# Hybrid layer with convolution, linear recurrence and a routed expert mixture

A Trainium2 kernel in Tile, and a series of changes to it. Each change is traced through the code, then its result is given.

The prologue normalises and modulates the tokens, runs a convolution branch and a recurrent branch, and projects them back into the residual `x1`. Routing then leaves each token's slot number per expert in `posm` and its weight in `gate`. The expert loop covers `e` from 0 to 30: TensorE multiplies gathered tokens by weights streamed through the `wide` tiles, ScalarE and VectorE apply the gating, and pairs of experts share one `yy` and one transposed selection `st` that scatters them into `x1`. The last expert runs after the loop in column cuts that `TAIL` interleaves with the final normalisation, and `rest` covers tokens beyond `CAP`. Tiles come from tagged pools in SBUF and PSUM, and the framework derives the waits between engines from the tracked reads and writes of those tiles.

## The inputs

The reference program's inputs, by name, type and shape:

~~~text
x: float32 [1, 256, 1024]
c: float32 [1, 1024]
ctx: float32 [1, 256, 1024]
c_ctx: float32 [1024]
w_ada: float32 [1, 1024, 6144]
b_ada: float32 [1, 6144]
norm1_g: float32 [1, 1024]
norm2_g: float32 [1, 1024]
w_in: float32 [1, 1024, 2048]
conv_dw: float32 [1, 31, 512]
conv_b: float32 [1, 512]
conv_ln_g: float32 [1, 512]
conv_ln_b: float32 [1, 512]
lru_conv_w: float32 [1, 4, 512]
lru_conv_b: float32 [1, 512]
lru_wa: float32 [1, 2, 8, 64, 64]
lru_ba: float32 [1, 2, 512]
lru_wx: float32 [1, 2, 8, 64, 64]
lru_bx: float32 [1, 2, 512]
lru_lam: float32 [1, 2, 512]
w_out: float32 [1, 1024, 1024]
router_wg: float32 [1, 1024, 4]
router_bg: float32 [1, 4]
router_we: float32 [1, 1024, 4, 8]
router_be: float32 [1, 4, 8]
w1: float32 [1, 32, 1024, 1024]
w3: float32 [1, 32, 1024, 1024]
w2: float32 [1, 32, 1024, 1024]
final_g: float32 [1024]
~~~

## The kernel

This version passes the check below. Parts that the changes do not touch are left out, as marked.

~~~python
from contextlib import ExitStack
import concourse.bass as bass
import concourse.tile as tile
from concourse import mybir
from concourse._compat import with_exitstack
F32 = mybir.dt.float32
F32R = mybir.dt.float32r
I32 = mybir.dt.int32
U32 = mybir.dt.uint32
AF = mybir.ActivationFunctionType
OP = mybir.AluOpType
AX = mybir.AxisListType
D = 1024
T = 256
E = 32
CAP = 64
EPS = 1e-6
NEG = -1.0e30
SLOTS = 17
WIDE = 9
WORDER = (0, 7, 5, 2, 1, 6, 4, 3, 8)
SP = 384
TAIL = "p0 p1 s0 f0 p2 s1 f1 p3 s2 f2 s3 f3"
CUTS = ((0, 256), (256, 256), (512, 256), (768, 256))
ORDER = """
# ... lines 26 to 35 left out
VTAPS = (31, 0, 9, 31)
PC = (0, 3)
SIDE = (1, 2,)
HI, LO = "SS", "GG"
SQ = ("SGGG", "SSSS")
LNSQ = "SGSG"
XC = ("VS", "SV")
WH, WL = "SSVV", "VVGV"
MH, ML = "GGGGGSSG", "GVGVGVGG"
GL = ("GG", "GG")
OS = "0010"
ZH, ZL = "SSSS", "GGGG"
FN = "VS"
COLS = {}
# ... lines 50 to 54 left out
NSP = _n
@with_exitstack
def hybrid_layer(ctx: ExitStack, tc: tile.TileContext, sp_d, x_d, c_d, bada_d, rb_d, fg_d, gw_d,
                 wada_d, win_d, wout_d, w1_d, w3_d, w2_d, out_d):
    nc = tc.nc
    V, S, G, P = nc.vector, nc.scalar, nc.gpsimd, nc.tensor
    dma = nc.sync.dma_start
    const = ctx.enter_context(tc.tile_pool(name="const", bufs=1))
    ohp = ctx.enter_context(tc.tile_pool(name="ohp", bufs=1))
    xgp = ctx.enter_context(tc.tile_pool(name="xgp", bufs=2))
    pro = ExitStack()
    wp = pro.enter_context(tc.tile_pool(name="wp", bufs=SLOTS))
    tmp = pro.enter_context(tc.tile_pool(name="tmp", bufs=2))
    big = pro.enter_context(tc.tile_pool(name="big", bufs=1))
    psp = ctx.enter_context(tc.tile_pool(name="psp", bufs=8, space=bass.MemoryType.PSUM))
    def bank():
        return psp.tile([128, 512], F32, name="bank")
    def slot():
        return wp.tile([128, 2048], F32, name="slot")
    def xgt():
        return xgp.tile([128, 2048], F32, name="xg")
    ctx.enter_context(tc.manual_schedule())
    x1 = const.tile([128, 2, D], F32, name="x1")
    sp = big.tile([128, NSP], F32, name="sp")
# ... lines 79 to 84 left out
    bada = big.tile([48, 128], F32, name="bada")
    nc.scalar.dma_start(bada, bada_d)
    rb = const.tile([1, 36], F32, name="rb")
    nc.scalar.dma_start(rb, rb_d)
    def col(name, i=None, n=1):
        a, b = COLS[name]
        return sp[:, a:b] if i is None else sp[:, a + i:a + i + n]
    xn = const.tile([128, 2, D], F32, name="xn")
    jp = xn[:, 0, 0:128]
    G.iota(jp, pattern=[[1, 128]], base=0, channel_multiplier=-1, allow_small_or_imprecise_dtypes=True)
    ident = const.tile([128, 128], F32, name="ident")
    V.tensor_scalar(ident, jp, 0.0, None, OP.is_equal)
    tri = const.tile([128, 128], F32, name="tri")
    V.tensor_scalar(tri, jp, 0.0, None, OP.is_gt)
    ones = const.tile([128, 128], F32, name="ones")
    V.memset(ones, 1.0)
    iota2 = const.tile([128, 128], F32, name="iota2")
    G.iota(iota2, pattern=[[1, 128]], base=1, channel_multiplier=0, allow_small_or_imprecise_dtypes=True)
    iota1 = iota2[:, 0:CAP]
    iota_e = const.tile([128, E], F32, name="iota_e")
    G.iota(iota_e, pattern=[[1, E]], base=0, channel_multiplier=0, allow_small_or_imprecise_dtypes=True)
    iota_g = const.tile([128, E], F32, name="iota_g")
    G.iota(iota_g, pattern=[[1, 4], [0, 8]], base=0, channel_multiplier=0, allow_small_or_imprecise_dtypes=True)
    lgs = []
    for t in range(2):
        lg = const.tile([128, 40], F32, name=f"lg{t}")
        V.memset(lg[:, 32:40], NEG)
        lgs.append(lg)
    half = const.tile([128, 4], F32, name="half")
    V.memset(half, -0.5)
    def t512():
        return tmp.tile([128, 512], F32, name="t512", bufs=7)
    g2bc = const.tile([128, D], F32, name="g2bc")
    fgbc = const.tile([128, D], F32, name="fgbc")
    g1bc = fgbc
    cbs = [g2bc[:, ct * 376:(ct + 1) * 376].rearrange("p (r t) -> p r t", r=4) for ct in range(2)]
    cbs += [big.tile([128, 4, 94], F32, name=f"cb{ct}") for ct in (2, 3)]
    for cb in cbs:
        G.memset(cb, 0.0)
    def warm(n):
        pw = bank()
        for _ in range(n):
            P.matmul(pw[:, 0:128], ones, ones, start=True, stop=True)
    def rsqrt_pow(ps, n, scale):
        ms = tmp.tile([128, 4], F32, name="ms")
        V.tensor_scalar(ms[:, 0:n], ps[:, 0:n], scale, EPS, OP.mult, OP.add)
        r = tmp.tile([128, 4], F32, name="r")
        G.tensor_tensor(r[:, 0:n], ms[:, 0:n], half[:, 0:n], OP.pow)
        return r
    def rsqrt_rows(r, n):
        pr = bank()
        for c in range(n):
            P.matmul(pr[:, c * 128:(c + 1) * 128], r[:, c:c + 1].to_broadcast([128, 128]), ident,
                     start=True, stop=True)
        return pr
    warm(12)
    xs = [slot().rearrange("p (k t) -> p k t", k=8) for _ in range(2)]
    sums = tmp.tile([128, 4], F32, name="sums")
# ... lines 143 to 157 left out
    silc = big.tile([128, 8, 32], F32, name="silc")
    G.memset(silc, 0.0)
    th = const.tile([128, 16], F32, name="th")
# ... lines 161 to 165 left out
    kh = const.tile([128, 8], F32, name="kh")
    nkh = const.tile([128, 8], F32, name="nkh")
    lw = const.tile([128, 5, 8], F32, name="lw")
# ... lines 169 to 189 left out
    mod_a = const.tile([128, 2, 2, 8], F32, name="mod_a")
    g1s = const.tile([128, 2, 8], F32, name="g1s")
# ... lines 192 to 205 left out
    def load_wz(q):
        w, hi, lo = slot(), slot_r(), slot_r()
        dma(w.rearrange("p (k n) -> p k n", k=2),
            win_d[q * 256:(q + 1) * 256, 0:1024].rearrange("(k p) n -> p k n", p=128))
        wz.append([v.rearrange("p (k n) -> p k n", k=2) for v in (hi, lo)])
        return w, hi, lo
    def ada_rows(pa):
        rows = t512()
        S.copy(rows[:, 0:128], pa[:, 0:128])
        return rows
    def ada_turn(rows):
        pt = bank()
        P.transpose(pt[:, 0:128], rows[:, 0:128], ident)
        return pt
    def ada_h(q, pt):
        ks = slice(q * 2, q * 2 + 2)
        V.tensor_tensor(mod_a.rearrange("p r s k -> p s k r")[:, :, ks],
                        pt[:, 0:128].rearrange("p (s b x) -> p s b x", s=2, b=2)[:, :, :, 0:2],
                        col("bada", 0, 16).rearrange("p (s k) -> p s k", s=2)[:, :, ks, None]
                        .to_broadcast([128, 2, 2, 2]), OP.add)
        for r in range(2):
            V.scalar_tensor_tensor(g1s[:, r, ks], mod_a[:, r, 1, ks], 1.0, col("n1")[:, ks], OP.add, OP.mult)
    def r(a):
        return a.bitcast(F32R)
    def slot_r():
        return r(slot())
    def f(a):
        return a.bitcast(F32)
    xh, xl = ([slot_r().rearrange("p (k t) -> p k t", k=4) for _ in range(2)] for _ in range(2))
    def modulated(k):
        for s in range(2):
            q = slice(s * T, (s + 1) * T)
            h, hi, lo = xs[s][:, k], xh[k // 4][:, k % 4, q], xl[k // 4][:, k % 4, q]
            S.activation(hi, h, AF.Identity, scale=g1s[:, s, k:k + 1], bias=mod_a[:, s, 0, k:k + 1])
            V.tensor_scalar(h, h, g1s[:, s, k:k + 1], mod_a[:, s, 0, k:k + 1], OP.mult, OP.add)
            V.tensor_tensor(lo, h, f(hi), OP.subtract)
    def split_hi(w, hi, lo, en):
        if en is S:
            S.copy(hi, w)
        else:
            en.tensor_copy(hi, w)
    def split_lo(w, hi, lo, en):
        en.tensor_tensor(lo, w, f(hi), OP.subtract)
    def load_win(c0, i):
        w = slot().rearrange("p (k n) -> p k n", k=4)
        dma(w, win_d[i * 512:(i + 1) * 512, c0:c0 + 512].rearrange("(k p) n -> p k n", p=128))
        return w
    def zproj(w, ct, n, ps=None, ks=range(8)):
        if ps is None:
            ps = bank()
        for k in ks:
            P.matmul(ps[:, 0:n], w[k // 4][:, k % 4, ct * 128:(ct + 1) * 128], xs[0][:, k, 0:n],
                     start=k == 0, stop=k == 7)
        return ps
# ... lines 260 to 264 left out
    def vgproj(ct, ks):
        for n, (wi, x) in enumerate(((0, xh), (0, xl), (1, xh))):
            for k in ks:
                for i in range(2):
                    c = i * 512 + ct * 128
                    P.matmul(pvg[ct][:, i * T:(i + 1) * T], wz[k // 2][wi][:, k % 2, c:c + 128],
                             x[k // 4][:, k % 4, 0:T],
                             start=k + i + n == 0, stop=k == 7 and i == 1 and n == 2, skip_group_check=True)
    def prepare(q):
        ada_h(q, pt)
        for k in range(2 * q, 2 * q + 2):
            modulated(k)
# ... lines 277 to 302 left out
    hy = xn.rearrange("p a (b t) -> p (a b) t", b=4)
    ypre, hsum = hy[:, 0:4], hy[:, 4:8]
    pus = {}
    def u_mm(ct):
        pu = pus[ct] = bank()
        for k in range(8):
            hi, lo = (v.rearrange("p (k n) -> p k n", k=4)[:, k % 4, ct * 128:(ct + 1) * 128]
                      for v in wu[k // 4][1:])
            for n, (w, x) in enumerate(((hi, xh), (hi, xl), (lo, xh))):
                P.matmul(pu, w, x[k // 4][:, k % 4], start=k + n == 0, stop=k == 7 and n == 2)
    def u_conv(ct):
        pu = pus.pop(ct)
# ... lines 315 to 322 left out
    def gate_mm(ct, d):
        pa, pi = pgt[ct, d] = bank(), bank()
        for n, ps in enumerate((pa, pi)):
            for h in range(2):
                q = slice(64 * h, 64 * h + 64)
                P.matmul(ps[q, :], gw[q, d * 8 + n * 4 + ct], uc_s[q, ct], start=True, stop=True,
                         tile_position=(64 * h, 64 * h))
    def gate_act(ct, d, sq):
        if d not in lru:
            lru[d] = [slot().rearrange("p (c t) -> p c t", c=4) for _ in range(3)]
        va, vv, vw = lru[d]
        q = d * 4 + ct
        pa, pi = pgt.pop((ct, d))
        tr, a, a2, ti = t512(), va[:, ct], vv[:, ct], vw[:, ct]
        S.activation(tr, pa, AF.Tanh, scale=0.5, bias=hb[:, q:q + 1])
        S.activation(a, tr, AF.Exp, scale=nkh[:, q:q + 1], bias=nkh[:, q:q + 1])
        S.activation(tr, tr, AF.Tanh, scale=kh[:, q:q + 1], bias=kh[:, q:q + 1])
        if sq is S:
            S.activation(a2, a, AF.Square)
        else:
            sq.tensor_tensor(a2, a, a, OP.mult)
        S.activation(ti, pi, AF.Tanh, scale=0.5, bias=hb[:, 8 + q:9 + q])
        tgt[ct, d] = tr
    def gate_v(ct, d):
        va, vv, vw = lru[d]
        V.scalar_tensor_tensor(vv[:, ct], vv[:, ct], 1.0, tgt.pop((ct, d)), OP.add, OP.mult)
        V.scalar_tensor_tensor(vw[:, ct], vw[:, ct], 1.0, uc_s[:, ct], OP.add, OP.mult)
    def root(ct, d):
        S.activation(lru[d][1][:, ct], lru[d][1][:, ct], AF.Sqrt, scale=0.25)
    def scan(ct, d):
        va, vv, vw = lru[d]
        v, w, a = vv[:, ct], vw[:, ct], va[:, ct]
        V.scalar_tensor_tensor(w, v, 0.5e-6, w, OP.max, OP.mult)
        if d == 0:
            V.tensor_tensor_scan(v[:, T:], a[:, T:], w[:, T:], 0.0, OP.mult, OP.add)
            V.tensor_tensor_scan(hsum[:, ct], a[:, 0:T], w[:, 0:T], v[:, 511:512], OP.mult, OP.add)
        else:
            V.tensor_tensor_scan(v[:, ::-1], a[:, ::-1], w[:, ::-1], 0.0, OP.mult, OP.add)
            V.tensor_tensor(hsum[:, ct], hsum[:, ct], v[:, 0:T], OP.add)
    def glu(ct):
        pv, pg = pvg[ct][:, 0:T], pvg[ct][:, T:]
        tg = t512()[:, 0:T]
        S.activation(tg, pg, AF.Tanh, scale=0.5)
        V.scalar_tensor_tensor(cbs[ct][:, :, 15:79], tg.rearrange("p (r t) -> p r t", r=4), 1.0,
                               pv.rearrange("p (r t) -> p r t", r=4), OP.add, OP.mult)
    def rows4(a):
        return a.rearrange("p (r t) -> p r t", r=4)
    yps = {}
    def ypart(ct):
        if ct not in yps:
            b = bank()
            for i, c in enumerate(PC):
                yps[c] = b[:, i * T:(i + 1) * T]
        return yps[ct]
    vtaps = [(ct, j) for ct in range(4) for j in range(VTAPS[ct])]
    staps = [(ct, j) for ct in SIDE for j in range(VTAPS[ct], 31)]
    nring = [0]
    def vtap():
        ct, j = vtaps.pop(0)
        y, x, w = rows4(ypart(ct) if ct in PC else ypre[:, ct]), cbs[ct][:, :, j:j + 64], dwh[:, j * 4 + ct:j * 4 + ct + 1]
        if j == 0:
            V.tensor_scalar(y, x, w, col("convb", ct), OP.mult, OP.add)
        else:
            V.scalar_tensor_tensor(rows4(ypre[:, ct]) if j == 30 else y, x, w, y, OP.mult, OP.add)
    def stap(vec=False):
        ct, j = staps.pop(0)
        n = VTAPS[ct]
        y, x, w = rows4(ypre[:, ct]), cbs[ct][:, :, j:j + 64], dwh[:, j * 4 + ct:j * 4 + ct + 1]
        acc = rows4(g2bc[:, 752:1008]) if n else y
        if j == 0:
            S.activation(acc, x, AF.Identity, scale=w, bias=col("convb", ct))
        elif j == n:
            S.mul(acc, x, w)
        else:
            p = rows4(fgbc[:, nring[0] % 4 * T:(nring[0] % 4 + 1) * T])
            nring[0] += 1
            if vec:
                V.tensor_scalar(p, x, w, None, OP.mult)
            else:
                S.mul(p, x, w)
            G.tensor_tensor(acc, acc, p, OP.add)
        if j == 30 and n:
            (V.tensor_tensor(y, acc, rows4(ypart(ct)), OP.add) if ct in PC else G.tensor_tensor(y, y, acc, OP.add))
    ada = {}
    GATES = {1: (0, 1), 2: (2, 3)}
    asteps = [(g, k) for g in (1, 2) for k in range(8)]
    def ada_step():
        g, k = asteps.pop(0)
        if k == 0:
            ada[g] = bank()
            for j in GATES[g]:
                for m in range(4):
                    c = 16 * g + 4 * j + m
                    P.matmul(ada[g][32 * j:32 * j + 32, m * 128:(m + 1) * 128],
                             ident[0:48, c:c + 1].to_broadcast([48, 32]), bada,
                             start=m == 0, stop=False, skip_group_check=True, tile_position=(0, 32 * j))
        w = slot()
        dma(w, wada_d[k * 128:(k + 1) * 128, g * 2048:(g + 1) * 2048])
        for j in range(4):
            P.matmul(ada[g][32 * j:32 * j + 32, :], silc[:, k, :], w[:, j * 512:(j + 1) * 512],
                     start=k == 0 and j not in GATES[g], stop=k == 7, skip_group_check=True,
                     tile_position=(0, 32 * j))
    g2r = const.tile([128, 512], F32, name="g2r")
    def ada_row(g):
        rows = t512() if g == 1 else g2r
        S.copy(rows, ada[g])
        return rows
    def ada_cols(g, rows):
# ... lines 431 to 433 left out
        m = gs[:, 1] if g == 1 else const.tile([128, 8], F32, name=f"mod{g}")
# ... lines 435 to 439 left out
    def rowbc(dst, rows, j0):
        for j in range(2):
            pr = bank()
            r = 32 * (j0 + j)
            P.matmul(pr, ones[r:r + 1, :], rows[r:r + 1, :], start=True, stop=True, tile_position=(r, 0))
            S.copy(dst[:, j * 512:(j + 1) * 512], pr)
    val = {}
    def load_wl():
        val["wl"] = [load_win(1536, i) for i in range(2)]
    def gelu_mm(ct):
        if ct % 2 == 0:
            val["pgl", ct // 2] = bank()
        zproj(val["wl"], ct, T, val["pgl", ct // 2][:, (ct % 2) * T:(ct % 2 + 1) * T])
    def gelu_act(ct):
        if ("ge", ct // 2) not in val:
            val["ge", ct // 2] = t512()
        S.activation(val["ge", ct // 2][:, (ct % 2) * T:(ct % 2 + 1) * T],
                     val["pgl", ct // 2][:, (ct % 2) * T:(ct % 2 + 1) * T], AF.Gelu_apprx_tanh)
    def lru_out(ct):
        G.tensor_tensor(hsum[:, ct], hsum[:, ct], val["ge", ct // 2][:, (ct % 2) * T:(ct % 2 + 1) * T], OP.mult)
    def mixt(kk, lo):
        if ("mix", kk // 2, lo) not in val:
            val["mix", kk // 2, lo] = r(t512())
        return val["mix", kk // 2, lo][:, (kk % 2) * T:(kk % 2 + 1) * T]
    def mixt_split(kk):
        if OS[kk // 2] == "0":
            return
        src = hy[:, kk]
        w = (src, mixt(kk, False), mixt(kk, True))
        split_hi(*w, engines[MH[kk]])
        split_lo(*w, engines[ML[kk]])
    def ln_mean():
        pm = bank()
        for ct in range(4):
            P.matmul(pm[:, 0:T], ones, ypre[:, ct], start=ct == 0, stop=ct == 3)
        val["mean"] = cbs[2].rearrange("p r t -> p (r t)")[:, 0:T]
        V.tensor_scalar(val["mean"], pm[:, 0:T], 1.0 / 512, None, OP.mult)
    def ln_sub(ct, en):
        V.tensor_tensor(ypre[:, ct], ypre[:, ct], val["mean"], OP.subtract)
        val["sq", ct] = sq = g2bc[:, ct * T:(ct + 1) * T]
        if en is S:
            S.activation(sq, ypre[:, ct], AF.Square)
        else:
            en.tensor_tensor(sq, ypre[:, ct], ypre[:, ct], OP.mult)
    def ln_var():
        pv = bank()
        for ct in range(4):
            for t in range(2):
                P.matmul(pv[:, t:t + 1], val["sq", ct][:, t * 128:(t + 1) * 128], ones[:, 0:1],
                         start=ct + t == 0, stop=ct == 3 and t == 1, skip_group_check=True)
        val["rs"] = rsqrt_pow(pv, 2, 1.0 / 512)
    def ln_rows():
        val["prv"] = rsqrt_rows(val["rs"], 2)
    def ln_out(ct):
        V.tensor_tensor(ypre[:, ct], ypre[:, ct], val["prv"][:, 0:T], OP.mult)
        S.activation(ypre[:, ct], ypre[:, ct], AF.Silu, scale=col("lng", ct), bias=col("lnb", ct))
    gs = const.tile([128, 2, 8], F32, name="gs")
    gsp = const.tile([128, 2, 8], F32, name="gsp")
    g2s = gs[:, 0]
    wr = col("wr").rearrange("p (k n) -> p k n", k=8)
    wrs = big.tile([128, 8, 36], F32, name="wrs")
    cst = const.tile([128, 36], F32, name="cst")
    def row(g):
        val["rows", g] = ada_row(g)
    def cols(g):
        val["mod", g] = ada_cols(g, val["rows", g])
    def g1_rows():
        rowbc(g1bc, val["rows", 1], 0)
    def second():
        G.tensor_scalar(g2s, val["mod", 2], 1.0, None, OP.add)
        G.tensor_tensor(g2s, g2s, col("n2"), OP.mult)
        G.tensor_tensor(wrs, wr, g2s[:, :, None].to_broadcast([128, 8, 36]), OP.mult)
    def quads():
        pt = bank()
        for i in range(4):
            for h in range(4):
                P.matmul(pt[32 * h:32 * h + 32, i * 4:(i + 1) * 4], ident[:, i::4], gs[:, :, h::4],
                         start=i == 0, stop=i == 3, skip_group_check=True, tile_position=(0, 32 * h))
        S.copy(gsp.rearrange("p j (a i) -> p i j a", i=4), pt[:, 0:16].rearrange("p (i j a) -> p i j a", i=4, j=2))
    def router_row():
        pc = bank()
        P.matmul(pc[0:1, 0:36], ones[0:1, 0:1], rb, start=True, stop=False)
        for k in range(8):
            P.matmul(pc[0:1, 0:36], val["mod", 1][:, k:k + 1], wr[:, k], start=False, stop=k == 7)
        val["crow"] = tmp.tile([1, 36], F32, name="crow")
        S.copy(val["crow"], pc[0:1, 0:36])
    def router_rows():
        pc = bank()
        P.matmul(pc[:, 0:36], ones[0:1, :], val["crow"], start=True, stop=True)
        S.copy(cst, pc[:, 0:36])
    wo = {}
    def load_wo(kk):
        wo[kk] = w = slot()
        dma(w.rearrange("p (k n) -> p k n", k=2), wout_d[kk * 128:(kk + 2) * 128, :].rearrange("(k p) n -> p k n", p=128))
    def wo_hi(kk):
        if OS[kk // 2] == "1":
            wo[kk] = (wo[kk], slot_r(), slot_r())
            split_hi(*wo[kk], engines[WH[kk // 2]])
    def wo_lo(kk):
        if OS[kk // 2] == "1":
            split_lo(*wo[kk], engines[WL[kk // 2]])
# ... lines 541 to 556 left out
    msq = const.tile([128, 2, 2], F32, name="msq")
    rstd = const.tile([128, 2], F32, name="rstd")
    posm = const.tile([128, 2, E], F32, name="posm")
    gate = const.tile([128, 2, E], F32, name="gate")
    msk = const.tile([128, 2, E], F32, name="msk")
    def resid(t, h):
        q = slice(h * 512, (h + 1) * 512)
        og = t512()
        V.tensor_tensor(og, po[t, h][0], g1bc[:, q], OP.mult)
        V.tensor_tensor(x1[:, t, q], x1[:, t, q], og, OP.add)
        S.activation(og, x1[:, t, q], AF.Square, accum_out=msq[:, t, h:h + 1])
    xks = {}
    def xtr(t, kq, cp):
        pt = bank()
        for k in range(4):
            c = (kq * 4 + k) * 128
            P.transpose(pt[:, k * 128:(k + 1) * 128], x1[:, t, c:c + 128], ident)
        xk = t512()
        cp(xk, pt)
        xks[t, kq] = xk
    def rms2(t):
        G.tensor_tensor(msq[:, t, 0:1], msq[:, t, 0:1], msq[:, t, 1:2], OP.add)
        G.tensor_scalar(msq[:, t, 0:1], msq[:, t, 0:1], 1.0 / D, EPS, OP.mult, OP.add)
        G.tensor_tensor(rstd[:, t:t + 1], msq[:, t, 0:1], half[:, 0:1], OP.pow)
        for h in range(2):
            S.mul(xn[:, t, h * 512:(h + 1) * 512], x1[:, t, h * 512:(h + 1) * 512], rstd[:, t:t + 1])
    pls = {}
    def rmm(t, kq):
        if kq == 0:
            pls[t] = bank()
        for k in range(kq * 4, kq * 4 + 4):
            P.matmul(pls[t][:, 0:36], xks[t, kq][:, (k % 4) * 128:(k % 4 + 1) * 128], wrs[:, k], start=k == 0,
                     stop=k == 7)
    def topk(t):
        lg, pl = lgs[t], pls[t]
        V.scalar_tensor_tensor(lg[:, 0:36], pl[:, 0:36], rstd[:, t:t + 1], cst, OP.mult, OP.add)
        m8 = tmp.tile([128, 8], F32, name="m8")
        i8 = tmp.tile([128, 8], U32, name="i8")
        f8 = tmp.tile([128, 8], F32, name="f8")
# ... lines 596 to 598 left out
        sc = tmp.tile([128, 8], F32, name="sc")
        pen = tmp.tile([128, E], F32, name="pen")
        V.tensor_scalar(pen, iota_g, f8[:, 0:1], NEG, OP.not_equal, OP.mult)
        V.tensor_tensor(pen, pen, lg[:, 0:32], OP.add)
        n8 = tmp.tile([128, 8], F32, name="n8")
        j8 = tmp.tile([128, 8], U32, name="j8")
        e8 = tmp.tile([128, 8], F32, name="e8")
# ... lines 606 to 608 left out
        m1 = tmp.tile([128, E], F32, name="m1")
# ... lines 610 to 612 left out
    def position(t):
        pp = bank()
        P.matmul(pp[:, 0:E], tri, msk[:, t], start=True, stop=t == 0)
        if t:
            P.matmul(pp[:, 0:E], ones, msk[:, 0], start=False, stop=True)
        V.scalar_tensor_tensor(posm[:, t], pp[:, 0:E], 1.0, msk[:, t], OP.add, OP.mult)
    def gates(t, sc, m8, n8, e8, m1):
        eg = tmp.tile([128, 4], F32, name="eg")
# ... lines 621 to 628 left out
        g0 = tmp.tile([128, E], F32, name="g0")
        V.tensor_scalar(g0, iota_e, e8[:, 0:1], sc[:, 5:6], OP.is_equal, OP.mult)
        V.tensor_tensor(gate[:, t], g0, m1, OP.add)
    def onehot(oh, t, g):
        V.tensor_tensor(oh[:, t], iota1[:, None, :].to_broadcast([128, 4, CAP]),
                        posm[:, t, g * 4:g * 4 + 4, None].to_broadcast([128, 4, CAP]), OP.is_equal)
    xg_s = {}
    def first_split(t):
        for h in range(2):
            q = slice(h * 512, (h + 1) * 512)
            w = (xn[:, t, q], r(t512()), r(t512()))
            xg_s[t, h] = w
            S.mul(w[1], x1[:, t, q], rstd[:, t:t + 1])
            split_lo(*w, engines[GL[t][h]])
    def quad(k):
        return slice(k // 4 * 512 + k % 4, k // 4 * 512 + 512, 4)
    def gather_mm(pg, i, k, oh, t):
        P.matmul(pg[:, i * 256:(i + 1) * 256], xn[:, t, quad(k)],
                 oh[:, t].rearrange("p e s -> p (e s)"), start=t + i == 0, stop=t == 1 and i == 1,
                 skip_group_check=True)
    def gather_out(xg, pg, i, k):
        if i == 0:
            S.activation(xg[:, k], pg[:, i * 256:(i + 1) * 256], AF.Identity, scale=gsp[:, 0, k:k + 1],
                         bias=gsp[:, 1, k:k + 1])
        else:
            V.tensor_scalar(xg[:, k], pg[:, i * 256:(i + 1) * 256], gsp[:, 0, k:k + 1], gsp[:, 1, k:k + 1],
                            OP.mult, OP.add)
    def gather_new(dt=F32):
        return (ohp.tile([128, 2, 4, CAP], dt, name="oh"),
                xgt().rearrange("p (k s) -> p k s", k=8))
    def first_hot(t):
        if t == 0:
            val["gn"], val["xg"] = gather_new(F32R)
        onehot(val["gn"], t, 0)
    def first_mm(t, k):
        if t + k % 2 == 0:
            val["pgs", k // 2] = bank()
        pg, i = val["pgs", k // 2], k % 2
        for n in (1, 2):
            P.matmul(pg[:, i * 256:(i + 1) * 256], xg_s[t, k // 4][n][:, quad(k % 4)],
                     val["gn"][:, t].rearrange("p e s -> p (e s)"), start=t + i == 0 and n == 1,
                     stop=t == 1 and i == 1 and n == 2, skip_group_check=True)
    def first_out(k):
        gather_out(val["xg"], val["pgs", k // 2], k % 2, k)
    def route(t):
        val["r", t] = topk(t)
    steps = dict(v=lambda ct: vgproj(ct, (6, 7)), l=glu, t=vtap, s=stap, i=lambda: stap(True), u=u_mm, c=u_conv, p=gate_mm,
# ... lines 676 to 678 left out
                 C=lambda ct: ln_sub(ct, engines[LNSQ[ct]]), Q=ln_var, R=ln_rows, N=ln_out, r=row, k=cols,
                 g=g1_rows, B=quads, I=wo_hi, J=wo_lo, X=mixt_split, Z=first_split, y=second, x=router_row, j=router_rows, L=load_wo, O=oproj, W=warm,
                 D=resid, Y=rms2, H=lambda t, k: xtr(t, k, S.copy if XC[t][k] == "S" else V.tensor_copy),
                 K=rmm, T=route, P=position, F=first_hot, G=first_mm, U=first_out,
                 A=lambda t: gates(t, *val["r", t]))
# ... lines 684 to 687 left out
    assert not (vtaps or staps or asteps)
    xg = val["xg"]
    sh2 = val["mod", 1]
    pro.close()
    wx = ctx.enter_context(tc.tile_pool(name="wx", bufs=1, reuse_waits="tile"))
    mo = ctx.enter_context(tc.tile_pool(name="mo", bufs=2, reuse_waits="tile"))
    turn = [0]
    def wide():
        n = WORDER[turn[0] % WIDE]
        turn[0] += 1
        return wx.tile([128, 4096], F32, name=f"wide{n}")
    for n in range(WIDE):
        wx.tile([128, 4096], F32, name=f"wide{n}")
    def pieces():
        left = [None, 0]
        def piece(n):
            if left[1] < n:
                left[:] = [wide(), 4096]
            a = 4096 - left[1]
            left[1] -= n
            return left[0][:, a:a + n]
        return piece
    def up(w_d, e, xs):
        ps = bank()
        for k4 in range(2):
            w = wide().rearrange("p (k n) -> p k n", k=4)
            dma(w, w_d[e, k4 * 512:(k4 + 1) * 512, :].rearrange("(p k) n -> p k n", p=128))
            for i in range(4):
                for h in range(2):
                    P.matmul(ps[64 * h:64 * h + 64, :], xs(k4 * 4 + i), w[:, i, h * 512:(h + 1) * 512],
                             start=k4 + i == 0, stop=k4 * 4 + i == 7, tile_position=(0, 64 * h))
        return ps
    def sel_build(*es):
        so = mo.tile([128, 2, 2, CAP], F32, name="so")
        for t in range(2):
            for i, e in enumerate(es):
                V.tensor_scalar(so[:, t, i], iota1, posm[:, t, e:e + 1], gate[:, t, e:e + 1], OP.is_equal, OP.mult)
        return so
    def sel_turn(so):
        pt = bank()
        for t in range(2):
            P.transpose(pt[:, t * 128:(t + 1) * 128], so[:, t].rearrange("p e s -> p (e s)"), ident)
        st = mo.tile([128, 256], F32, name="st")
        S.copy(st, pt[:, 0:256])
        return st
    def scatter_mm(st, yy, t, h):
        pz = bank()
        P.matmul(pz, st[:, t * 128:(t + 1) * 128], yy[:, h * 512:(h + 1) * 512], start=True, stop=True)
        return pz
    def scatter_add(pz, t, h):
        q = slice(h * 512, (h + 1) * 512)
        V.tensor_tensor(x1[:, t, q], x1[:, t, q], pz, OP.add)
    TH = ((0, 0), (0, 1), (1, 0), (1, 1))
    fmi = const.tile([1, 1], I32, name="fmi")
    def rest(base):
        pcs = mo.tile([128, 2, E], F32, name="pcs", bufs=1)
        V.tensor_scalar(pcs, posm, -float(base), None, OP.add)
        with tc.For_i(0, E) as ev:
            pc = mo.tile([128, 2, 2], F32, name="pc", bufs=1)
            V.tensor_copy(pc[:, :, 0:1], pcs[:, :, bass.ds(ev, 1)])
            V.tensor_copy(pc[:, :, 1:2], gate[:, :, bass.ds(ev, 1)])
            aux = wide()
            oh = aux[:, 0:256].rearrange("p (t s) -> p t s", t=2)
            so = aux[:, 256:512].rearrange("p (t s) -> p t s", t=2)
            st = aux[:, 512:768]
            for t in range(2):
                V.tensor_scalar(oh[:, t], iota2, pc[:, t, 0:1], None, OP.is_equal)
                V.tensor_scalar(so[:, t], oh[:, t], pc[:, t, 1:2], None, OP.mult)
            xg, gg, gt = (aux[:, (i + 1) * 1024:(i + 2) * 1024] for i in range(3))
            xg, gt = (v.rearrange("p (k s) -> p k s", k=8) for v in (xg, gt))
            yy = wide()[:, 0:1024]
            for k in range(8):
                pg = bank()
                for t in range(2):
                    P.matmul(pg[:, 0:128], xn[:, t, k * 128:(k + 1) * 128], oh[:, t], start=t == 0, stop=t == 1)
                V.tensor_scalar(xg[:, k], pg[:, 0:128], g2s[:, k:k + 1], sh2[:, k:k + 1], OP.mult, OP.add)
            def prod(w_d, xs):
                ps = [bank(), bank()]
                for k4 in range(2):
                    w = wide().rearrange("p (k n) -> p k n", k=4)
                    dma(w, w_d[bass.ds(ev, 1), k4 * 512:(k4 + 1) * 512, :].rearrange("o (k p) n -> p (o k) n", p=128))
                    for i in range(4):
                        for h in range(2):
                            P.matmul(ps[h], xs[:, k4 * 4 + i], w[:, i, h * 512:(h + 1) * 512],
                                     start=k4 + i == 0, stop=k4 * 4 + i == 7)
                return ps
            pa = prod(w1_d, xg)
            for h in range(2):
                S.activation(gg[:, h * 512:(h + 1) * 512], pa[h], AF.Silu)
            pb = prod(w3_d, xg)
            for h in range(2):
                q = slice(h * 512, (h + 1) * 512)
                V.tensor_tensor(gg[:, q], gg[:, q], pb[h], OP.mult)
                pt = bank()
# ... lines 782 to 786 left out
            for t in range(2):
                P.transpose(pt[:, t * 128:(t + 1) * 128], so[:, t], ident)
            V.tensor_copy(st, pt[:, 0:256])
            for h in range(2):
                q = slice(h * 512, (h + 1) * 512)
                V.tensor_tensor(yy[:, q], py[h], g2bc[:, q], OP.mult)
                for t in range(2):
                    pz = bank()
                    P.matmul(pz, st[:, t * 128:(t + 1) * 128], yy[:, q], start=True, stop=True)
                    V.tensor_tensor(x1[:, t, q], x1[:, t, q], pz, OP.add)
    for e in range(E - 1):
        xs = lambda k: xg[:, k, (e % 4) * CAP:(e % 4 + 1) * CAP]
        if e % 2 == 0:
            so = sel_build(e, e + 1) if e < E - 2 else sel_build(e, e)
        gat = e % 2 == 1 and e // 4 < E // 4 - 1
        if gat and e % 4 == 1:
            noh, nxg = gather_new()
            onehot(noh, 0, e // 4 + 1)
            onehot(noh, 1, e // 4 + 1)
        pa = up(w1_d, e, xs)
        sl = mo.tile([128, 512], F32, name="sl", bufs=1)
        S.activation(sl, pa, AF.Silu)
        if e == 0:
            rowbc(g2bc, g2r, 2)
        if e % 2 == 0:
            st = sel_turn(so)
        pb = up(w3_d, e, xs)
        gg = sl
# ... lines 815 to 817 left out
        if gat:
# ... lines 819 to 822 left out
            for k in range(2):
                gather_out(nxg, pgs[0], k, k0 + k)
        elif e % 2 == 0 and e:
            for n in range(3):
                pzs.append(scatter_mm(*prev, *TH[n]))
                if n < 2:
                    scatter_add(pzs[n], *TH[n])
# ... lines 830 to 832 left out
        gt = mo.tile([128, 4, 128], F32, name="gt", bufs=1)
# ... lines 834 to 840 left out
        elif pzs:
            pzs.append(scatter_mm(*prev, *TH[3]))
            for n in range(2, 4):
                scatter_add(pzs[n], *TH[n])
        gts = lambda f: gt[:, f % 4, 64 * (f // 4):64 * (f // 4) + 64]
        py = up(w2_d, e, gts)
        if e % 2 == 0:
            yy = mo.tile([128, D], F32, name="yy", bufs=1)
        for h in range(2):
            o = (e % 2) * 64 if e < E - 2 else 64 * h
            V.tensor_tensor(yy[o:o + 64, h * 512:(h + 1) * 512], py[64 * h:64 * h + 64, :],
                            g2bc[64 * h:64 * h + 64, h * 512:(h + 1) * 512], OP.mult)
        if e % 2 == 1:
            prev = (st, yy)
        if e % 4 == 3:
            xg = nxg
        if e == 1:
            fmx = mo.tile([128, 1], F32, name="fmx")
            V.tensor_reduce(fmx, posm.rearrange("p t e -> p (t e)"), AX.X, OP.max)
            fpt = bank()
            P.transpose(fpt[0:1, 0:128], fmx, ident)
            fmr = mo.tile([1, 1], F32, name="fmr")
            V.tensor_reduce(fmr, fpt[0:1, 0:128], AX.X, OP.max)
            V.tensor_copy(fmi, fmr)
        if e == 2:
            nmax = nc.values_load(fmi[0:1, 0:1], min_val=0, max_val=T)
        if e == 2:
            dma(fgbc[0:1, :], fg_d)
            for j in range(2):
                pr = bank()
                P.matmul(pr, ones[0:1, :], fgbc[0:1, j * 512:(j + 1) * 512], start=True, stop=True)
                S.copy(fgbc[:, j * 512:(j + 1) * 512], pr)
    n_cut = len(CUTS)
    ms = mo.tile([128, 2, n_cut + 1], F32, name="ms", bufs=1)
    ots = xgt().rearrange("p (t d) -> p t d", t=2)
    sqr = mo.tile([128, 256], F32, name="sqr", bufs=1)
    piece = pieces()
    e = E - 1
    so = sel_build(e, e)
    g2q = g2r.rearrange("p (i c) -> p i c", c=128)
    for h in range(2):
        o = slice(64 * h, 64 * h + 64)
        V.tensor_copy(g2q[o], g2bc[o].rearrange("p (i h c) -> p i h c", h=2, c=128)[:, :, h])
    def up_half(w_d, b):
        ps = bank()
        for k4 in range(2):
            w = piece(2048).rearrange("p (k n) -> p k n", k=4)
            dma(w, w_d[e, k4 * 512:(k4 + 1) * 512, b * 512:(b + 1) * 512].rearrange("(p i) n -> p i n", p=128))
            for i in range(4):
                for h in range(2):
                    P.matmul(ps[64 * h:64 * h + 64, 0:256], xg[:, k4 * 4 + i, 3 * CAP:],
                             w[:, i, h * 256:(h + 1) * 256], start=k4 + i == 0, stop=k4 * 4 + i == 7,
                             tile_position=(0, 64 * h))
        return ps
    def up_whole(w_d):
        ps = bank()
        for k4 in range(2):
            w = wide().rearrange("p (k n) -> p k n", k=4)
            dma(w, w_d[e, k4 * 512:(k4 + 1) * 512, :].rearrange("(p k) n -> p k n", p=128))
            for i in range(4):
                for b in range(2):
                    for h in range(2):
                        c = b * 512 + h * 256
                        P.matmul(ps[64 * h:64 * h + 64, b * 256:(b + 1) * 256], xg[:, k4 * 4 + i, 3 * CAP:],
                                 w[:, i, c:c + 256], start=k4 + i + b == 0, stop=k4 * 4 + i == 7 and b == 1,
                                 skip_group_check=True, tile_position=(0, 64 * h))
        return ps
    def scatter_last_but_one(t):
        for h in range(2):
            q, o = slice(h * 512, (h + 1) * 512), slice(64 * h, 64 * h + 64)
            pz = bank()
            P.matmul(pz, st[o, t * 128:(t + 1) * 128], yy[o, q], start=True, stop=True, tile_position=(64 * h, 0))
            V.tensor_tensor(x1[:, t, q], x1[:, t, q], pz, OP.add)
    gls = {}
    def gate_half(b, pb):
        V.tensor_tensor(gls[b], gls[b], pb[:, 0:256], OP.mult)
    def turn_half(b):
        pt = bank()
        for j in range(2):
            P.transpose(pt[:, j * 128:(j + 1) * 128], gls[b][:, j * 128:(j + 1) * 128], ident)
        V.tensor_copy(gl[:, b * 256:b * 256 + 128], pt[:, 0:128])
        S.copy(gl[:, b * 256 + 128:b * 256 + 256], pt[:, 128:256])
    def glT(f):
        c = (f // 4) * 256 + (f % 2) * 128 + (f % 4) // 2 * 64
        return gl[:, c:c + 64]
    gl = mo.tile([128, 4, 128], F32, name="gt", bufs=1).rearrange("p j s -> p (j s)")
    gsl = mo.tile([128, 512], F32, name="sl", bufs=1)
    pa = up_whole(w1_d)
    S.activation(gsl, pa, AF.Silu)
    for t in range(2):
        scatter_last_but_one(t)
    st = sel_turn(so)
    for b in range(2):
        gls[b] = gsl[:, b * 256:(b + 1) * 256]
        pb = up_half(w3_d, b)
        gate_half(b, pb)
        if b == 0:
            turn_half(0)
    pys = [bank() for _ in CUTS]
    def down(i, f, w):
        n = CUTS[i][1]
        for h in range(2):
            P.matmul(pys[i][64 * h:64 * h + 64, 0:n // 2], glT(f), w[:, h * n // 2:(h + 1) * n // 2],
                     start=f == 0, stop=f == 7, tile_position=(0, 64 * h))
    for f2 in range(2):
        w = piece(2048).rearrange("p (k n) -> p k n", k=2)
        for f in range(2):
            dma(w[:, f], w2_d[e, (f2 * 2 + f) * 128:(f2 * 2 + f + 1) * 128, :])
            for i, (c0, n) in enumerate(CUTS):
                down(i, f2 * 2 + f, w[:, f, c0:c0 + n])
        if f2 == 0:
            turn_half(1)
    def part(i):
        c0, n = CUTS[i]
        w = piece(4 * n).rearrange("p (k n) -> p k n", n=n)
        dma(w, w2_d[e, 512:1024, c0:c0 + n].rearrange("(k p) n -> p k n", p=128))
        for f in range(4):
            down(i, 4 + f, w[:, f])
    yyl = mo.tile([128, D], F32, name="yy", bufs=1)[:, 0:512].rearrange("p (i c) -> p i c", c=128)
    def part_out(i):
        V.tensor_tensor(yyl[:, i], pys[i][:, 0:128], g2q[:, i], OP.mult)
    def spread(i):
        pz = [bank(), bank()]
        for t in range(2):
            for h in range(2):
                o = slice(64 * h, 64 * h + 64)
                P.matmul(pz[h][:, t * 128:(t + 1) * 128], st[o, t * 128:(t + 1) * 128], yyl[o, i],
                         start=t == 0, stop=t == 1, skip_group_check=True, tile_position=(64 * h, 0))
        return pz
    def finish(i, pz):
        c0, n = CUTS[i]
        q = slice(c0, c0 + n)
        last = i == n_cut - 1
        for h in range(2):
            c = slice(c0 + 128 * h, c0 + 128 * h + 128)
            V.tensor_tensor(x1[:, :, c], x1[:, :, c], pz[h][:, 0:256].rearrange("p (t c) -> p t c", t=2), OP.add)
        for t in range(2):
            S.activation(sqr[:, 0:n], x1[:, t, q], AF.Square, accum_out=ms[:, t, i:i + 1])
            if not last:
                G.tensor_tensor(ots[:, t, q], x1[:, t, q], fgbc[:, q], OP.mult)
        if last:
            V.tensor_reduce(ms[:, :, n_cut:], ms[:, :, 0:i], AX.X, OP.add)
            V.tensor_scalar(ms[:, :, n_cut:], ms[:, :, n_cut:], 1.0 / D, EPS, OP.mult, OP.add)
            V.scalar_tensor_tensor(ms[:, :, 0:1], ms[:, :, i:i + 1], 1.0 / D, ms[:, :, n_cut:], OP.mult, OP.add)
            G.tensor_tensor(ms[:, :, n_cut:], ms[:, :, 0:1], half[:, 0:2, None], OP.pow)
            V.tensor_tensor(ots[:, :, q], x1[:, :, q], fgbc[:, None, q].to_broadcast([128, 2, n]), OP.mult)
    pzs = {}
    for w in TAIL.split():
        i = int(w[1])
        if w[0] == "p":
            part(i)
            part_out(i)
        elif w[0] == "s":
            pzs[i] = spread(i)
        else:
            finish(i, pzs[i])
    for t in range(2):
        rms = ms[:, t, n_cut:]
        S.mul(ots[:, t, 0:SP], ots[:, t, 0:SP], rms)
        V.tensor_scalar(ots[:, t, SP:], ots[:, t, SP:], rms, None, OP.mult)
        (nc.sync, nc.scalar)[t].dma_start(out_d[t * 128:(t + 1) * 128, :], ots[:, t])
    def final():
        for t in range(2):
            m = mo.tile([128, 2], F32, name="m")
            ot = wide()[:, 0:D]
            S.activation(ot, x1[:, t], AF.Square, accum_out=m[:, 0:1])
            V.tensor_scalar(m[:, 0:1], m[:, 0:1], 1.0 / D, EPS, OP.mult, OP.add)
            G.tensor_tensor(m[:, 1:2], m[:, 0:1], half[:, 0:1], OP.pow)
            V.scalar_tensor_tensor(ot, x1[:, t], m[:, 1:2], fgbc, OP.mult, OP.mult)
            dma(out_d[t * 128:(t + 1) * 128, :], ot)
    with tc.If(nmax > CAP):
        rest(CAP)
        with tc.If(nmax > CAP + 128):
            rest(CAP + 128)
        final()
def kernel(**inputs):
# ... lines 1017 to 1020 left out
    def cols(a):
        return a.reshape(-1, 128).T
# ... lines 1023 to 1042 left out
    for name, a in arrays.items():
        feed[f"in_{name}_dram"] = np.ascontiguousarray(a)
        args.append(nc.dram_tensor(f"in_{name}_dram", a.shape, F32, kind="ExternalInput").ap())
    out = nc.dram_tensor("out_0_dram", (T, D), F32, kind="ExternalOutput").ap()
# ... lines 1047 to 1051 left out
~~~

## The check

Each version is built for the chip and then run in the instruction-level simulator with its race detector on. The run must end, and the outputs must be finite and agree with the reference within bounds. A version can fail by a data race (a PSUM bank conflict among them), a semaphore race, a deadlock, NaN or inf, wrong values, a read of memory that it has not written, or a refusal by the build. The simulator fills memory that was never written with NaN and refuses most reads of bytes that still belong to an earlier tile. Tile gives a tile its slot at its first write; tiles of one tag take their slots in the order in which the code first writes them, while other ready work may be reordered; a deadlock over slots is found when the kernel is built.

## Change 1, to the kernel above

~~~diff
--- before.py
+++ after.py
@@ -717,11 +717,12 @@
                     P.matmul(ps[64 * h:64 * h + 64, :], xs(k4 * 4 + i), w[:, i, h * 512:(h + 1) * 512],
                              start=k4 + i == 0, stop=k4 * 4 + i == 7, tile_position=(0, 64 * h))
         return ps
-    def sel_build(*es):
+    def sel_build(e0):
         so = mo.tile([128, 2, 2, CAP], F32, name="so")
         for t in range(2):
-            for i, e in enumerate(es):
-                V.tensor_scalar(so[:, t, i], iota1, posm[:, t, e:e + 1], gate[:, t, e:e + 1], OP.is_equal, OP.mult)
+            for i in range(2):
+                V.tensor_scalar(so[:, t, i], iota1, posm[:, t, e0 + i:e0 + i + 1],
+                                gate[:, t, e0 + i:e0 + i + 1], OP.is_equal, OP.mult)
         return so
     def sel_turn(so):
         pt = bank()
@@ -797,7 +798,7 @@
     for e in range(E - 1):
         xs = lambda k: xg[:, k, (e % 4) * CAP:(e % 4 + 1) * CAP]
         if e % 2 == 0:
-            so = sel_build(e, e + 1) if e < E - 2 else sel_build(e, e)
+            so = sel_build(e)
         gat = e % 2 == 1 and e // 4 < E // 4 - 1
         if gat and e % 4 == 1:
             noh, nxg = gather_new()
@@ -847,7 +848,7 @@
         if e % 2 == 0:
             yy = mo.tile([128, D], F32, name="yy", bufs=1)
         for h in range(2):
-            o = (e % 2) * 64 if e < E - 2 else 64 * h
+            o = (e % 2) * 64
             V.tensor_tensor(yy[o:o + 64, h * 512:(h + 1) * 512], py[64 * h:64 * h + 64, :],
                             g2bc[64 * h:64 * h + 64, h * 512:(h + 1) * 512], OP.mult)
         if e % 2 == 1:
@@ -876,11 +877,6 @@
     sqr = mo.tile([128, 256], F32, name="sqr", bufs=1)
     piece = pieces()
     e = E - 1
-    so = sel_build(e, e)
-    g2q = g2r.rearrange("p (i c) -> p i c", c=128)
-    for h in range(2):
-        o = slice(64 * h, 64 * h + 64)
-        V.tensor_copy(g2q[o], g2bc[o].rearrange("p (i h c) -> p i h c", h=2, c=128)[:, :, h])
     def up_half(w_d, b):
         ps = bank()
         for k4 in range(2):
@@ -925,17 +921,14 @@
         return gl[:, c:c + 64]
     gl = mo.tile([128, 4, 128], F32, name="gt", bufs=1).rearrange("p j s -> p (j s)")
     gsl = mo.tile([128, 512], F32, name="sl", bufs=1)
-    pa = up_whole(w1_d)
-    S.activation(gsl, pa, AF.Silu)
-    for t in range(2):
-        scatter_last_but_one(t)
-    st = sel_turn(so)
     for b in range(2):
+        pa = up_half(w1_d, b)
         gls[b] = gsl[:, b * 256:(b + 1) * 256]
+        S.activation(gls[b], pa[:, 0:256], AF.Silu)
+        if b:
+            turn_half(0)
         pb = up_half(w3_d, b)
         gate_half(b, pb)
-        if b == 0:
-            turn_half(0)
     pys = [bank() for _ in CUTS]
     def down(i, f, w):
         n = CUTS[i][1]
@@ -956,34 +949,37 @@
         dma(w, w2_d[e, 512:1024, c0:c0 + n].rearrange("(k p) n -> p k n", p=128))
         for f in range(4):
             down(i, 4 + f, w[:, f])
-    yyl = mo.tile([128, D], F32, name="yy", bufs=1)[:, 0:512].rearrange("p (i c) -> p i c", c=128)
     def part_out(i):
-        V.tensor_tensor(yyl[:, i], pys[i][:, 0:128], g2q[:, i], OP.mult)
+        c0, n = CUTS[i]
+        for h in range(2):
+            q = slice(c0 + h * n // 2, c0 + (h + 1) * n // 2)
+            V.tensor_tensor(yy[64:128, q], pys[i][64 * h:64 * h + 64, 0:n // 2], g2bc[64 * h:64 * h + 64, q],
+                            OP.mult)
     def spread(i):
-        pz = [bank(), bank()]
+        c0, n = CUTS[i]
+        pz = []
         for t in range(2):
-            for h in range(2):
-                o = slice(64 * h, 64 * h + 64)
-                P.matmul(pz[h][:, t * 128:(t + 1) * 128], st[o, t * 128:(t + 1) * 128], yyl[o, i],
-                         start=t == 0, stop=t == 1, skip_group_check=True, tile_position=(64 * h, 0))
+            pz.append(bank())
+            P.matmul(pz[t][:, 0:n], st[:, t * 128:(t + 1) * 128], yy[:, c0:c0 + n], start=True, stop=True)
         return pz
     def finish(i, pz):
         c0, n = CUTS[i]
         q = slice(c0, c0 + n)
         last = i == n_cut - 1
-        for h in range(2):
-            c = slice(c0 + 128 * h, c0 + 128 * h + 128)
-            V.tensor_tensor(x1[:, :, c], x1[:, :, c], pz[h][:, 0:256].rearrange("p (t c) -> p t c", t=2), OP.add)
         for t in range(2):
+            V.tensor_tensor(x1[:, t, q], x1[:, t, q], pz[t][:, 0:n], OP.add)
             S.activation(sqr[:, 0:n], x1[:, t, q], AF.Square, accum_out=ms[:, t, i:i + 1])
             if not last:
                 G.tensor_tensor(ots[:, t, q], x1[:, t, q], fgbc[:, q], OP.mult)
         if last:
-            V.tensor_reduce(ms[:, :, n_cut:], ms[:, :, 0:i], AX.X, OP.add)
-            V.tensor_scalar(ms[:, :, n_cut:], ms[:, :, n_cut:], 1.0 / D, EPS, OP.mult, OP.add)
-            V.scalar_tensor_tensor(ms[:, :, 0:1], ms[:, :, i:i + 1], 1.0 / D, ms[:, :, n_cut:], OP.mult, OP.add)
-            G.tensor_tensor(ms[:, :, n_cut:], ms[:, :, 0:1], half[:, 0:2, None], OP.pow)
-            V.tensor_tensor(ots[:, :, q], x1[:, :, q], fgbc[:, None, q].to_broadcast([128, 2, n]), OP.mult)
+            for t in range(2):
+                V.tensor_reduce(ms[:, t, n_cut:], ms[:, t, 0:i], AX.X, OP.add)
+                V.tensor_scalar(ms[:, t, n_cut:], ms[:, t, n_cut:], 1.0 / D, EPS, OP.mult, OP.add)
+            for t in range(2):
+                V.scalar_tensor_tensor(ms[:, t, 0:1], ms[:, t, i:i + 1], 1.0 / D, ms[:, t, n_cut:], OP.mult, OP.add)
+                G.tensor_tensor(ms[:, t, n_cut:], ms[:, t, 0:1], half[:, 0:1], OP.pow)
+            for t in range(2):
+                V.tensor_tensor(ots[:, t, q], x1[:, t, q], fgbc[:, q], OP.mult)
     pzs = {}
     for w in TAIL.split():
         i = int(w[1])
~~~

The change drops the last expert's separate selection, `g2q` and `up_whole` path, pairs it with the previous expert in `sel_build`, `yy` and `st`, and handles the tail per token half. Two things are to be checked: whether `spread` reads only columns of `yy` written in both 64-row halves, and whether the `st` kept from the loop holds the matching expert's selection in each half.

At `e = 30` the loop takes a new `yy` tile and, with `o = (e % 2) * 64` equal to 0, writes `yy[0:64]` in columns 0 to 511 and then 512 to 1023. `part_out(i)` writes `yy[64:128, q]` in two runs of 128 columns, which cover `c0` to `c0 + 255`. `TAIL` puts each `p` ahead of the `s` with its digit, so `spread(i)` reads 256 columns that are written in both row halves.

At `e = 30`, `sel_build(e)` fills `so[:, t, 0]` from column 30 and `so[:, t, 1]` from column 31 of `posm` and `gate`, inside `E = 32`. `sel_turn(so)` carries them to rows 0 to 63 and 64 to 127 of `st`, and the tail does not assign `st` again. Rows of `yy` and `st` therefore agree, and one matmul over 128 rows adds experts 30 and 31.

The Silu of what `up_half(w1_d, b)` returns fills the 256 columns of `gls[b]`, and `turn_half(0)` at `b = 1` follows `gate_half(0, pb)`. Each token half of `ms` is reduced before its column 0 is overwritten.

Verdict: it passes the check.

Result: the version passed the check.

## Change 2, on top of change 1

This one passes the check and is taken as given; some later changes start from it.

~~~diff
--- before.py
+++ after.py
@@ -888,25 +888,6 @@
                              w[:, i, h * 256:(h + 1) * 256], start=k4 + i == 0, stop=k4 * 4 + i == 7,
                              tile_position=(0, 64 * h))
         return ps
-    def up_whole(w_d):
-        ps = bank()
-        for k4 in range(2):
-            w = wide().rearrange("p (k n) -> p k n", k=4)
-            dma(w, w_d[e, k4 * 512:(k4 + 1) * 512, :].rearrange("(p k) n -> p k n", p=128))
-            for i in range(4):
-                for b in range(2):
-                    for h in range(2):
-                        c = b * 512 + h * 256
-                        P.matmul(ps[64 * h:64 * h + 64, b * 256:(b + 1) * 256], xg[:, k4 * 4 + i, 3 * CAP:],
-                                 w[:, i, c:c + 256], start=k4 + i + b == 0, stop=k4 * 4 + i == 7 and b == 1,
-                                 skip_group_check=True, tile_position=(0, 64 * h))
-        return ps
-    def scatter_last_but_one(t):
-        for h in range(2):
-            q, o = slice(h * 512, (h + 1) * 512), slice(64 * h, 64 * h + 64)
-            pz = bank()
-            P.matmul(pz, st[o, t * 128:(t + 1) * 128], yy[o, q], start=True, stop=True, tile_position=(64 * h, 0))
-            V.tensor_tensor(x1[:, t, q], x1[:, t, q], pz, OP.add)
     gls = {}
     def gate_half(b, pb):
         V.tensor_tensor(gls[b], gls[b], pb[:, 0:256], OP.mult)
~~~

## Change 3, on top of change 2

~~~diff
--- before.py
+++ after.py
@@ -953,14 +953,11 @@
             if not last:
                 G.tensor_tensor(ots[:, t, q], x1[:, t, q], fgbc[:, q], OP.mult)
         if last:
-            for t in range(2):
-                V.tensor_reduce(ms[:, t, n_cut:], ms[:, t, 0:i], AX.X, OP.add)
-                V.tensor_scalar(ms[:, t, n_cut:], ms[:, t, n_cut:], 1.0 / D, EPS, OP.mult, OP.add)
-            for t in range(2):
-                V.scalar_tensor_tensor(ms[:, t, 0:1], ms[:, t, i:i + 1], 1.0 / D, ms[:, t, n_cut:], OP.mult, OP.add)
-                G.tensor_tensor(ms[:, t, n_cut:], ms[:, t, 0:1], half[:, 0:1], OP.pow)
-            for t in range(2):
-                V.tensor_tensor(ots[:, t, q], x1[:, t, q], fgbc[:, q], OP.mult)
+            V.tensor_reduce(ms[:, :, n_cut:], ms[:, :, 0:i], AX.X, OP.add)
+            V.tensor_scalar(ms[:, :, n_cut:], ms[:, :, n_cut:], 1.0 / D, EPS, OP.mult, OP.add)
+            V.scalar_tensor_tensor(ms[:, :, 0:1], ms[:, :, i:i + 1], 1.0 / D, ms[:, :, n_cut:], OP.mult, OP.add)
+            G.tensor_tensor(ms[:, :, n_cut:], ms[:, :, 0:1], half[:, 0:2, None], OP.pow)
+            V.tensor_tensor(ots[:, :, q], x1[:, :, q], fgbc[:, None, q].to_broadcast([128, 2, n]), OP.mult)
     pzs = {}
     for w in TAIL.split():
         i = int(w[1])
~~~

The change replaces the per-`t` loops in the last step of `finish` with single instructions that cover both token halves of `ms` and `ots`. Two things are to be checked: whether the `tensor_reduce` into `ms[:, :, n_cut:]` keeps one sum per `t`, and whether the `half[:, 0:2, None]` and `fgbc[:, None, q]` operands match their outputs in shape and value.

`ms` has shape `[128, 2, 5]`, `n_cut` is 4, and in the last step `i` is 3. The `tensor_reduce` reads `[128, 2, 3]` and writes `[128, 2, 1]`. `AX.X` folds the innermost axis only: for `fmx` the code first flattens `posm` with `"p t e -> p (t e)"` to fold both. Each `t` therefore keeps its own sum of cuts 0 to 2. The reduce stands ahead of the `scalar_tensor_tensor` that overwrites `ms[:, :, 0:1]`, and that instruction reads column 3, which the two `accum_out=ms[:, t, i:i + 1]` activations above have filled. The framework tracks these accesses and places the waits.

`V.memset(half, -0.5)` fills all four columns, so `half[:, 0:2, None]` is `[128, 2, 1]` of the exponent, the shape of `ms[:, :, 0:1]` and of the result. `fgbc[:, None, q]` is `[128, 1, 256]`, and the broadcast to `[128, 2, n]` gives both `t` the same gains, matching `x1[:, :, q]` and `ots[:, :, q]`. The closing loop then reads each half's own `ms[:, t, n_cut:]`.

Verdict: it passes the check.

Result: the version passed the check.

## Change 4, to the kernel above

~~~diff
--- before.py
+++ after.py
@@ -979,11 +979,14 @@
             if not last:
                 G.tensor_tensor(ots[:, t, q], x1[:, t, q], fgbc[:, q], OP.mult)
         if last:
-            V.tensor_reduce(ms[:, :, n_cut:], ms[:, :, 0:i], AX.X, OP.add)
-            V.tensor_scalar(ms[:, :, n_cut:], ms[:, :, n_cut:], 1.0 / D, EPS, OP.mult, OP.add)
-            V.scalar_tensor_tensor(ms[:, :, 0:1], ms[:, :, i:i + 1], 1.0 / D, ms[:, :, n_cut:], OP.mult, OP.add)
-            G.tensor_tensor(ms[:, :, n_cut:], ms[:, :, 0:1], half[:, 0:2, None], OP.pow)
-            V.tensor_tensor(ots[:, :, q], x1[:, :, q], fgbc[:, None, q].to_broadcast([128, 2, n]), OP.mult)
+            for t in range(2):
+                V.tensor_reduce(ms[:, t, n_cut:], ms[:, t, 0:i], AX.X, OP.add)
+                V.tensor_scalar(ms[:, t, n_cut:], ms[:, t, n_cut:], 1.0 / D, EPS, OP.mult, OP.add)
+            for t in range(2):
+                V.scalar_tensor_tensor(ms[:, t, 0:1], ms[:, t, i:i + 1], 1.0 / D, ms[:, t, n_cut:], OP.mult, OP.add)
+                G.tensor_tensor(ms[:, t, n_cut:], ms[:, t, 0:1], half[:, 0:1], OP.pow)
+            for t in range(2):
+                V.tensor_tensor(ots[:, t, q], x1[:, t, q], fgbc[:, q], OP.mult)
     pzs = {}
     for w in TAIL.split():
         i = int(w[1])
~~~

The change splits the joint instructions in the last step of `finish` into loops that handle each token half of `ms` and `ots` separately. Two things are to be checked: whether each `ms[:, t, 0:1]` is overwritten only after its `tensor_reduce` has read it, and whether the two-dimensional slices give every operand the shape and value its instruction needs for that `t`.

With `i = 3` and `n_cut = 4`, the first loop reduces `ms[:, t, 0:3]` into `ms[:, t, 4:5]` and scales it in place, for `t` 0 and then 1. The second loop then writes `ms[:, t, 0:1]` from columns 3 and 4. Both reduces precede the first overwrite in VectorE's program. The Trainium skill's page "VectorE: DVE Perf Modes" states that its drain does not make a read after a write on the same engine safe, so the framework's tracked dependency on column 4 supplies that wait. GpSimd's `pow` reads column 0 and overwrites column 4 of one `t`, after the VectorE instruction that read it; the other `t` occupies separate elements.

Each `ms[:, t, n_cut:]`, `ms[:, t, 0:1]` and `half[:, 0:1]` is `[128, 1]`, and `half` holds -0.5 throughout. `ots[:, t, q]`, `x1[:, t, q]` and `fgbc[:, q]` are all `[128, 256]`. The two adds over `h` above have completed columns `c0` to `c0 + 255` of `x1` for both `t`, so every product uses finished sums and the gains of its own columns.

Verdict: it passes the check.

Result: the version passed the check.

## Change 5, on top of change 2

~~~diff
--- before.py
+++ after.py
@@ -848,7 +848,7 @@
         if e % 2 == 0:
             yy = mo.tile([128, D], F32, name="yy", bufs=1)
         for h in range(2):
-            o = (e % 2) * 64
+            o = (e % 2) * 64 if e < E - 2 else 64 * h
             V.tensor_tensor(yy[o:o + 64, h * 512:(h + 1) * 512], py[64 * h:64 * h + 64, :],
                             g2bc[64 * h:64 * h + 64, h * 512:(h + 1) * 512], OP.mult)
         if e % 2 == 1:
~~~

The change makes the loop's last expert write its two column halves of `yy` at row offset `64 * h`, where both used `(e % 2) * 64`. Two things are to be checked: whether `yy[0:64]` holds that expert's result in every column that `spread` reads, and whether `yy[64:128]` holds only the final expert's result when `spread` reads it.

At `e = 30` the test `e < E - 2` is false, so `o` is 0 for `h = 0` and 64 for `h = 1`. The new `yy` tile receives `yy[0:64, 0:512]` and `yy[64:128, 512:1024]`. After the loop `part_out` writes rows 64 to 127 only, so `yy[0:64, 512:1024]` is never written in this tile. The tag has `bufs=1`: those bytes were filled by the tile made at `e = 28` and still belong to it. `TAIL` passes `s0` and `s1`, which read columns 0 to 511. Then `s2` makes `spread(2)` read `yy[:, c0:c0 + n]` with `c0 = 512`, and rows 0 to 63 there are the earlier tile's, so the simulator refuses the read. A chip would scatter expert 28's old result by expert 30's selection.

`yy[64:128, 512:1024]` first takes expert 30's second half, and `part_out(2)` and `part_out(3)` replace it before `s2` and `s3`. Those rows hold expert 31 alone, but expert 30's columns 512 to 1023 are lost. That second fault would show only in the finished output; the read in `s2` comes first.

Verdict: it reads memory that it has not written, or goes out of bounds.

Result: the version read memory that it had not written, or went out of bounds.

~~~text
RuntimeError: Attempt to read data for sbuf tensor yy_4708 (id: 489) accessed memory that's potentially conflicting with
  - yy_4533 (line 849, id: 470)
~~~
